# A change to a kernel

A Trainium2 kernel in raw Bass. Each change is traced through the code before it is run; then its result is given, and at the end why.

## The inputs

From the reference program:

~~~python
D_MODEL = 1024
BATCH = 1
SEQ = 256
DEPTH = 1
CHUNK = 64
CONV_CH = D_MODEL
CONV_K = 31
D_INNER = 2 * D_MODEL
HEAD_DIM = 64
N_HEADS = D_INNER // HEAD_DIM
N_GROUPS = 8
HEADS_PER_GROUP = N_HEADS // N_GROUPS
D_STATE = 128
SSM_CONV_K = 4
XBC_CH = D_INNER + 2 * N_GROUPS * D_STATE
FFN_HIDDEN = ((8 * D_MODEL // 3 + 255) // 256) * 256
RMS_EPS = 1e-6
LN_EPS = 1e-5
OFF_Z = 2 * CONV_CH
OFF_XBC = OFF_Z + D_INNER
OFF_DT = OFF_XBC + XBC_CH
OFF_GATE = OFF_DT + N_HEADS
IN_COLS = OFF_GATE + 2 * D_MODEL
LRU_HEADS = 16
LRU_HEAD_DIM = 64
D_LRU = LRU_HEADS * LRU_HEAD_DIM
SC_GROUPS = 8
SC_GROUP_DIM = 64
D_SC = SC_GROUPS * SC_GROUP_DIM
D_MIX = D_LRU + D_SC
D_IN = 2 * D_LRU + 3 * D_SC
LRU_CONV_WIDTH = 4
SC_CONV_WIDTH = 3
RG_C = 8.0
D_FF = 3 * D_MODEL
FFN_CONV_WIDTH = 3
EPS = 1e-6
_drawn_inputs = setup_inputs
def setup_inputs(seed=0):
    out = dict(first_inputs(seed))
    for name, value in second_inputs(seed + 1).items():
        if name != "x":
            out[name + "_2"] = value
    return out
def setup_inputs(seed=0):
    import zlib
    import numpy as np
    out = dict(_drawn_inputs(seed))
    spreads = {}
    factors = {'gate_b': 8.0,
     'glu_b': 4.783,
     'conv_ln_b': 5.726,
     'conv_pw_b': 3.452,
     'ssm_conv_b': 2.689,
     'norm1_g_2': 5.926,
     'lru_conv_b_2': 27.568,
     'lru_ba_2': 64.0,
     'lru_bx_2': 64.0,
     'norm2_g_2': 46.376,
     'final_g_2': 7.493}
    for name, (base, spread) in spreads.items():
        noise = np.random.default_rng([zlib.crc32(name.encode()), seed]).standard_normal(out[name].shape)
        drawn = base * np.exp(spread * noise) if base else spread * noise
        out[name] = jnp.asarray(drawn.astype(out[name].dtype))
    for name, factor in factors.items():
        out[name] = (out[name] * factor).astype(out[name].dtype)
    return out
~~~

## The kernel

This version passes the check below. Parts that the changes do not touch are left out, as marked.

~~~python
from contextlib import ExitStack
import numpy as np
import concourse.bass as bass
from concourse import mybir
F32 = mybir.dt.float32
F32R = mybir.dt.float32r
ALU = mybir.AluOpType
ACT = mybir.ActivationFunctionType
P = 128
T = 256
D = 1024
KD = D // P
TT = T // P
PIECE = 8 * P
RING = 8
LEAD = 6
PAIRS = RING // 2
CONV_K = 31
PAD = CONV_K - 1
GROUPS = 8
HEADS = 32
# ... lines 22 to 26 left out
KF = FFN // P
# ... lines 28 to 38 left out
GLU0 = 0
# ... lines 40 to 42 left out
GATES0 = LOOP0 + 8 * (GROUPS - 2)
TAIL0 = GATES0 + 2 * KD + 2
IN_AT, OUT_AT = (0, 1, 3, 4, 6, 7), (2, 5)
PW0 = TAIL0 + 2
MIX0 = PW0 + KD
UP1 = MIX0 + KD
DOWN1 = UP1 + 2 * KF
LRUX0 = DOWN1 + KF
# ... lines 51 to 66 left out
AT = {}
NPAR = 0
for _name, _n in PARAMS:
    AT[_name] = NPAR
# ... lines 71 to 75 left out
class Count:
    def __init__(self, sem):
        self.sem, self.n, self.turn = sem, 0, None
    def value(self):
        return self.n if self.turn is None else self.n + self.per * self.turn
    def up(self, instruction):
        instruction.then_inc(self.sem, 1)
        self.n += 1
        return self.value()
    def enter(self, turn, per):
        self.turn, self.per, self.start = turn, per, self.n
    def leave(self, turns):
        assert self.n - self.start == self.per, (self.n - self.start, self.per)
        self.n, self.turn = self.start + self.per * turns, None
def hybrid_kernel(nc, x_in, weights, params_in, w_dt, lru_w, consts, out):
    cs_dram = nc.dram_tensor("cs_dram", [HEADS + HPG, T], F32).ap()
    stack = ExitStack()
    with stack:
        def sb(name, shape, dt=F32, scope=stack):
            return scope.enter_context(nc.sbuf_tensor(name, shape, dt))
        def sem(name):
            return stack.enter_context(nc.semaphore(name))
# ... lines 98 to 101 left out
        h_hi = sb("h_hi", [P, KD, T], F32R)
        h_lo = sb("h_lo", [P, KD, T], F32R)
        par = sb("par", [P, NPAR])
# ... lines 105 to 109 left out
        scale = sb("scale", [P, TT])
# ... lines 111 to 117 left out
        acc = sb("acc", [P, KD, T], scope=s1)
        s1.close()
        s2 = ExitStack()
        conv_hi = sb("conv_hi", [P, KD, T], F32R, s2)
        conv_lo_pad = sb("conv_lo_pad", [P, KD * PAD], scope=s2)
        conv_lo = sb("conv_lo", [P, KD, T], F32R, s2)
# ... lines 124 to 127 left out
        gates = sb("gates", [P, 2 * KD, T], scope=s3)
# ... lines 129 to 140 left out
        wdt = sb("wdt", [P, KD, HEADS], scope=s3)
# ... lines 142 to 157 left out
        sp = sb("sp", [P, 8, KD], scope=s5)
# ... lines 159 to 164 left out
        A = [stack.enter_context(nc.psum_tensor(f"A{i}", [P, 512], F32)) for i in range(4)]
        B = stack.enter_context(nc.psum_tensor("B", [P, 4, 512], F32))
        sums = A[3][:, 0:TT]
        rstd = A[3][:, T:2 * T]
        A_SUMS, B_SUMS = (A[0], A[1]), (B[:, 0, :], B[:, 1, :])
        def acc_out(m):
            return B[:, m // 2, (m % 2) * T:(m % 2 + 1) * T]
        loaded = [sem(f"loaded{i}") for i in range(PAIRS)]
        x_loaded, const_loaded = sem("x_loaded"), sem("const_loaded")
        hi_ready, lo_ready, pieces_done = sem("hi_ready"), sem("lo_ready"), sem("pieces_done")
        pad_ready = sem("pad_ready")
        squares_ready, sums_ready = sem("squares_ready"), sem("sums_ready")
        mean_ready, scale_ready, rstd_ready = sem("mean_ready"), sem("scale_ready"), sem("rstd_ready")
        staged, stage_hi, operand_ready = sem("staged"), sem("stage_hi"), sem("operand_ready")
# ... lines 179 to 184 stand in the diff
        conv_ready, silu_ready = sem("conv_ready"), sem("silu_ready")
        cb_ready, cb_used, xt_ready, xdt_ready = sem("cb_ready"), sem("cb_used"), sem("xt_ready"), sem("xdt_ready")
        seg_ready, dec_ready, m_ready, y_ready, yz_ready = (
            sem("seg_ready"), sem("dec_ready"), sem("m_ready"), sem("y_ready"), sem("yz_ready"))
        ysq_ready, ynhi_ready, yn_ready = (
            sem("ysq_ready"), sem("ynhi_ready"), sem("yn_ready"))
        conv_sum_ready, centred, conv_norm, mix_drained = (
            sem("conv_sum_ready"), sem("centred"), sem("conv_norm"), sem("mix_drained"))
        x_new, lru_w_loaded, c_ready, sp_exp = sem("x_new"), sem("lru_w_loaded"), sem("c_ready"), sem("sp_exp")
        copied, xp_ready, bd_ready, bd_drained, a_ready, m2_ready, mult_ready, gelu_ready = (
            sem("copied"), sem("xp_ready"), sem("bd_ready"), sem("bd_drained"), sem("a_ready"), sem("m2_ready"),
            sem("mult_ready"), sem("gelu_ready"))
        sc_copied, tap_ready, conv2_ready = sem("sc_copied"), sem("tap_ready"), sem("conv2_ready")
        out_ready, stored = sem("out_ready"), sem("stored")
        def col(name, c, n=1):
            return par[:, AT[name] + c:AT[name] + c + n]
# ... lines 201 to 204 left out
        def _(sp_):
            sp_.dma_start(x[:, :, :], x_in).then_inc(x_loaded, 16)
            sp_.dma_start(par[:, :], params_in).then_inc(const_loaded, 16)
            sp_.dma_start(cst[:, :], consts).then_inc(const_loaded, 16)
            sp_.dma_start(wdt[:, :, :], w_dt).then_inc(const_loaded, 16)
# ... lines 210 to 227 left out
        def _(pool):
            nc.gpsimd.memset(half[:, :], -0.5).then_inc(pad_ready, 1)
            nc.gpsimd.memset(zero[:, :].bitcast(F32), 0.0).then_inc(pad_ready, 1)
            nc.gpsimd.memset(v[:, :, 0:PAD], 0.0).then_inc(pad_ready, 1)
            nc.gpsimd.memset(ubuf[:, :, 0:SSM_K - 1], 0.0).then_inc(pad_ready, 1)
            pool.wait_ge(pad_ready, 4)
            def rsqrt(n):
                pool.wait_ge(mean_ready, n)
                nc.gpsimd.tensor_tensor(scale[:, :], moment[:, :], half[:, :], ALU.pow).then_inc(scale_ready, 1)
            def split_lo(p, turn=0):
                s = p % RING
                pool.wait_ge(hi_ready, p + 1 + 8 * turn)
                nc.gpsimd.tensor_tensor(w_lo[:, s, :], raw[:, s, :], w_hi[:, s, :].bitcast(F32),
                                        ALU.subtract).then_inc(lo_ready, 1)
            rsqrt(1)
            pool.wait_ge(lo_ready, LEAD)
            for p in range(GLU0 + LEAD, TURN0 + LEAD):
                split_lo(p)
            for p in range(TURN0, LOOP0):
                split_lo(p + LEAD)
                if p == TURN0 + 4:
                    rsqrt(2)
            with pool.Fori(0, GROUPS - 2) as i:
                for n in range(8):
                    split_lo(LOOP0 + n + LEAD, i)
                    if n == 5:
# ... lines 254 to 262 stand in the diff
            pool.wait_ge(lo_ready, LRUX0 + LEAD)
            for p in range(LRUX0, OUT2):
                split_lo(p + LEAD)
            for n in range(15, 17):
                rsqrt(n)
        @block.tensor
        def _(pe):
            mm = nc.tensor.matmul
            def tile(slot, j, hi, lo, dst, first, last, free=False):
                wh = w_hi[:, slot, j * P:(j + 1) * P]
                wl = w_lo[:, slot, j * P:(j + 1) * P]
# ... lines 274 to 283 stand in the diff
            def clear_accumulators():
                for b in range(4):
                    mm(B[:, b, :], zero[:, :], zero[:, :].unsqueeze(1).to_broadcast([P, 4, P]), start=True,
                       stop=False, skip_group_check=True)
            def square_sums(src, n0, banks=None):
                order = [(t, c) for c in range(KD) for t in range(TT)] if banks else \
                    [(t, c) for t in range(TT) for c in range(KD)]
                for t, c in order:
                    if t == 0:
                        pe.wait_ge(squares_ready, n0 + c + 1)
                    dst = banks[t][:, 0:1] if banks else sums[:, t:t + 1]
                    ins = mm(dst, src[:, c, t * P:(t + 1) * P], ones[:, 0:1], start=c == 0, stop=c == KD - 1)
                ins.then_inc(sums_ready, 1)
            def spread_scale(n):
                pe.wait_ge(scale_ready, n)
                for t in range(TT):
                    ins = mm(rstd[:, t * P:(t + 1) * P], scale[:, t:t + 1].to_broadcast([P, P]), ident, start=True,
                             stop=True)
                ins.then_inc(rstd_ready, 1)
# ... lines 303 to 321 stand in the diff
            for n, src in enumerate([dtw[0:HEADS, 0, 0:P], dtw[0:HEADS, 0, P:T], dtw[0:HEADS, 1, 0:P],
                                     dtw[0:HEADS, 1, P:T], dtw[0:HEADS, 2, 0:P]]):
                ins = nc.tensor.transpose(A[3][:, n * HEADS:(n + 1) * HEADS], src, ident[0:HEADS, 0:HEADS])
            ins.then_inc(tok_psum, 1)
            def ring_bank(o):
                return A[o % 3][:, 0:T]
            def single(p, o, turn=0, g=0):
                if o >= 3:
                    pe.wait_ge(drained, o - 2 + 6 * g)
                chunk_piece(p, turn, ring_bank(o), h_hi, h_lo)
            for o in range(6):
                single(SSM0 + o, o)
            def cb(g):
# ... lines 335 to 337 left out
                mm(A[3][:, T:T + P], gb[:, 0, P:T], gb[:, 1, P:T], start=True, stop=True).then_inc(cb_ready, 1)
# ... lines 339 to 363 left out
            def out_piece(p, turn, g, c):
                pe.wait_ge(lo_ready, p + 1 + 8 * turn)
# ... lines 366 to 368 left out
                ins.then_inc(pieces_done, 1)
# ... lines 370 to 380 left out
                    chain[s](0)
            with pe.Fori(0, GROUPS - 2) as i:
                group_turn(i + 1, LOOP0, i)
            g = GROUPS - 1
            for s in range(2 * KD):
                single(GATES0 + s + (s >= 2) + (s >= 4), 6 * GROUPS + s)
                if s in (1, 3):
# ... lines 388 to 402 stand in the diff
            for m in range(KD):
                if m < 3:
# ... lines 405 to 427 stand in the diff
                up_pair(UP1, j, 0, staged, STAGED_FFN1 + j - 1)
            with pe.Fori(1, UP1_TURNS) as i:
                for j in range(4):
                    up_pair(UP1, j, i, staged, i * 4 + (STAGED_FFN1 + j - 1))
            for j in range(UP1_TURNS * 4, KF):
                up_pair(UP1, j, 0, staged, STAGED_FFN1 + j - 1)
            def down_turns(p, turns, operand):
                with pe.Fori(0, turns) as i:
                    for m in range(KD):
                        pe.wait_ge(lo_ready, p + m + 1 + 8 * i)
                        if m == 0:
                            pe.wait_ge(operand_ready, i * 8 + (operand + 8))
# ... lines 440 to 443 left out
                        ins.then_inc(pieces_done, 1)
# ... lines 445 to 447 left out
            for n in range(DOWN1_REST * KD):
# ... lines 449 to 452 left out
                if m == 0:
                    pe.wait_ge(operand_ready, done1 + 2 * KD + k + 1)
                ins = tile(p % RING, n % 8, hid_hi[:, 2 * KD + k, :], hid_lo[:, 2 * KD + k, :], acc_out(m),
                           False, False, True)
                if n % 8 == 7:
                    ins.then_inc(pieces_done, 1)
# ... lines 459 to 462 left out
            ops = done1 + KF
            def block_gates(c):
                pe.wait_ge(xp_ready, c + 1)
                if c == 0:
                    pe.wait_ge(lru_w_loaded, 16)
                if c >= 2:
                    pe.wait_ge(bd_drained, c - 1)
                mm(B[:, 2 * (c % 2), 0:T], bd[:, c, 0, :], xp[:, c, 0:T], start=True, stop=True)
                mm(B[:, 2 * (c % 2) + 1, 0:T], bd[:, c, 1, :], xp[:, c, 0:T], start=True,
                   stop=True).then_inc(bd_ready, 1)
# ... lines 473 to 479 stand in the diff
                bank = [0, 1, 2, 3][n % 4]
                if n < 3:
                    pe.wait_ge(copied, KD)
                if n >= 4:
                    pe.wait_ge(staged, STAGED_SC + (n - 4) // 3 + 1)
                chunk_piece(SC0 + n, 0, A[bank][:, 0:T], h_hi, h_lo)
                if n == 0:
# ... lines 487 to 496 left out
            for n in range(KSC * KD):
# ... lines 498 to 501 left out
                if m == 0:
                    pe.wait_ge(operand_ready, ops + k + 1)
                ins = tile(p % RING, n % 8, sc_hi[:, k, :], sc_lo[:, k, :], acc_out(m), False, False, True)
                if n % 8 == 7:
                    ins.then_inc(pieces_done, 1)
            ops += KSC
            for m in range(KD):
                p = OUT2 + KSC + m
                pe.wait_ge(lo_ready, p + 1)
                for k in range(KD):
                    if m == 0:
                        pe.wait_ge(operand_ready, ops + k + 1)
                    ins = tile(p % RING, k, lru_hi[:, k, :], lru_lo[:, k, :], acc_out(m), False, False, True)
                ins.then_inc(pieces_done, 1)
# ... lines 516 to 520 left out
            for j in range(2, 4):
                up_pair(UP2, j, 0, pairs_drained, KD + j - 1)
            with pe.Fori(1, UP2_TURNS) as i:
                for j in range(4):
                    up_pair(UP2, j, i, pairs_drained, i * 4 + (KD + j - 1))
# ... lines 526 to 530 left out
        def _(act):
            F = nc.scalar.activation
            own = Count(act_steps)
            def split_hi(p, turn=0):
                if p >= PIECES:
                    return
                s = p % RING
                if p % 2 == 0:
                    act.wait_ge(loaded[s // 2], 16 * (p // RING + 1) + 16 * turn)
                if p >= RING:
                    act.wait_ge(pieces_done, p + 1 - RING + 8 * turn)
                F(w_hi[:, s, :], raw[:, s, :], ACT.Copy).then_inc(hi_ready, 1)
            def split_stage(n, dst, turn=0, per=0):
                act.wait_ge(staged, n + 1 + per * turn)
                F(dst, stage[:, n % 2, :], ACT.Copy).then_inc(stage_hi, 1)
            act.wait_ge(x_loaded, 16)
            for c in range(KD):
                F(acc[:, c, :], x[:, c, :], ACT.Square).then_inc(squares_ready, 1)
            for p in range(2):
                split_hi(p)
            for k in range(KD):
                act.wait_ge(staged, k + 1)
                F(h_hi[:, k, :], acc[:, k, :], ACT.Copy).then_inc(stage_hi, 1)
# ... lines 554 to 565 stand in the diff
                act.wait_ge(pieces_done, p + 1)
                if c >= 2:
                    act.wait_ge(pairs_drained, c - 1)
# ... lines 569 to 579 stand in the diff
                act.dma_start(csrow[:, :, :], src.partition_broadcast(P)).then_inc(csrow_loaded, 16)
            def drain_input(s, g, p, turn):
                act.wait_ge(pieces_done, p + 1 + 8 * turn)
                if s < 4:
                    F(ubuf[:, s, SSM_K - 1:], ring(s), ACT.Copy).then_inc(drained, 1)
                else:
                    F(zs[:, s - 4, :], ring(s), ACT.Silu).then_inc(drained, 1)
            def ring(o):
                return A[o % 3][:, 0:T]
            load_csrow(0)
            act.wait_ge(pad_ready, 4)
# ... lines 591 to 593 left out
            def silu_bc(g):
                for j in (0, 1):
                    act.wait_ge(conv_ready, 4 * g + (j + 1))
                    F(gb[:, j, :], gb[:, j, :], ACT.Silu).then_inc(silu_ready, 1)
            def silu_x(g):
                for j in (2, 3):
                    act.wait_ge(conv_ready, 4 * g + (j + 1))
                    F(gb[:, j, :], gb[:, j, :], ACT.Silu).then_inc(silu_ready, 1)
            def exponents(g):
# ... lines 603 to 608 left out
                act.wait_ge(act_steps, n)
                load_csrow(g + 1)
            def decays(g):
                F(dec[:, :, :], dec[:, :, :], ACT.Exp, scale=-1.0).then_inc(dec_ready, 1)
            def y_squares(g):
                act.wait_ge(yz_ready, g + 1)
                F(ysq[:, :, :], y[:, :, :], ACT.Square).then_inc(ysq_ready, 1)
            def yn_high(g):
                act.wait_ge(scale_read, g + 2)
                F(yn_hi[:, :, :], y[:, :, :], ACT.Copy).then_inc(ynhi_ready, 1)
            act.wait_ge(scale_read, 1)
            exponents(0)
            def group_turn(g, base, t, at, count):
# ... lines 622 to 627 left out
                drain_input(0, g, base + at[0], t)
                silu_x(g)
                split()
                drain_input(1, g, base + at[1], t)
# ... lines 632 to 635 left out
                drain_input(2, g, base + at[2], t)
                split()
                drain_input(3, g, base + at[3], t)
# ... lines 639 to 642 left out
                drain_input(4, g, base + at[4], t)
                exponents(g + 1)
                split()
                yn_high(g)
                drain_input(5, g, base + at[5], t)
                while left:
                    split()
            group_turn(0, TURN0, 0, range(6), 6)
            with act.Fori(0, GROUPS - 2) as i:
                own.enter(i, 3 * HPG)
                group_turn(i + 1, LOOP0, i, IN_AT, 8)
                own.leave(GROUPS - 2)
# ... lines 655 to 688 stand in the diff
                split_stage(staged_n + m, h_hi[:, m, :])
            staged_n += KD
            def copy_and_square(src, dst_copy, dst_square):
                if dst_copy is not None:
                    F(dst_copy, src, ACT.Copy).then_inc(act_steps, 1)
                    own.n += 1
                F(dst_square, src, ACT.Square).then_inc(squares_ready, 1)
            for m in range(KD):
                split_hi(MIX0 + m + LEAD)
                act.wait_ge(pieces_done, MIX0 + m + 1)
                copy_and_square(A[(72 + m) % 3][:, 0:T], m_wide[:, m, :], sq_wide[:, m, 0:T])
            def residual_squares(n):
                for c in range(KD):
                    act.wait_ge(x_new, n + c + 1)
                    F(sq_wide[:, c, 0:T], x[:, c, :], ACT.Square).then_inc(squares_ready, 1)
# ... lines 704 to 707 left out
            def ffn_pair(p, turn, n, dst, dyn):
                split_hi(p + LEAD, turn)
                act.wait_ge(pieces_done, p + 1 + 8 * turn)
                F(stage2[:, (p // 2) % 2, :], A[(p // 2) % 2 * 2][:, 0:T], ACT.Silu).then_inc(gate_ready, 1)
                split_hi(p + 1 + LEAD, turn)
                act.wait_ge(staged, n + 1)
                F(dst, stage[:, (p // 2) % 2, :], ACT.Copy).then_inc(stage_hi, 1)
# ... lines 715 to 723 left out
            for m in range(KD):
                act.wait_ge(pieces_done, DOWN1 + 2 * KD + (DOWN1_REST * (m | 1) + DOWN1_REST - 1) // 8 + 1)
# ... lines 726 to 728 left out
            act.wait_ge(act_steps, n)
            F(sp[:, 1, :], sp[:, 0, :], ACT.Exp, scale=-1.0).then_inc(sp_exp, 1)
# ... lines 731 to 734 left out
            def lru_gates(c):
                act.wait_ge(bd_ready, c + 1)
                F(rg[:, c, :], B[:, 2 * (c % 2), 0:T], ACT.Sigmoid, bias=col("lru_ba_2", c)).then_inc(act_steps, 1)
                own.n += 1
                F(ig[:, c, :], B[:, 2 * (c % 2) + 1, 0:T], ACT.Sigmoid, bias=col("lru_bx_2", c)).then_inc(bd_drained, 1)
            for c in range(KD):
                split_hi(LRUX0 + c + LEAD)
                act.wait_ge(pieces_done, LRUX0 + c + 1)
                if c >= 2:
                    act.wait_ge(xp_ready, c - 1)
                F(u2[:, c % 2, LRU_K - 1:], A[c % 3][:, 0:T], ACT.Copy).then_inc(copied, 1)
                if c >= 1:
                    lru_gates(c - 1)
            for n in range(3 * KSC):
                split_hi(SC0 + n + LEAD)
                k, j = n // 3, n % 3
                if j == 0:
                    act.wait_ge(pieces_done, SC0 + n + 1)
                    if k >= 2:
                        act.wait_ge(staged, STAGED_SC + k - 1)
                    F(stage2[:, k % 2, :], A[n % 4][:, 0:T], ACT.Copy).then_inc(sc_copied, 1)
# ... lines 756 to 759 left out
                if 2 <= n < 6:
                    act.wait_ge(c_ready, 1)
                    act.wait_ge(bd_drained, KD)
                    for c in range(2 * n - 4, 2 * n - 2):
                        last = own.up(F(a_t[:, c, :], rg[:, c, :], ACT.Exp, scale=sp[:, 7, c:c + 1]))
                        F(th[:, c, :], rg[:, c, :], ACT.Tanh, scale=sp[:, 7, c:c + 1]).then_inc(act_steps, 1)
                        own.n += 1
                if n == 5:
                    act.wait_ge(act_steps, own.n)
                    F(rg[:, :, :], a_t[:, :, :], ACT.Square).then_inc(a_ready, 1)
                if n == 7:
                    act.wait_ge(m2_ready, 1)
                    F(th[:, :, :], th[:, :, :], ACT.Sqrt, scale=-1.0).then_inc(mult_ready, 1)
            staged_n += KSC
            for c in range(KD):
                split_hi(LRUG0 + c + LEAD)
                act.wait_ge(pieces_done, LRUG0 + c + 1)
                if c >= 2:
                    act.wait_ge(staged, staged_n + c - 1)
                F(stage2[:, c % 2, :], A[c % 4][:, 0:T], ACT.Gelu_apprx_tanh).then_inc(gelu_ready, 1)
# ... lines 780 to 787 left out
            def hid2_high(n, b):
                act.wait_ge(staged, n + (staged_n + 1))
                at = slice(n, n + 1) if isinstance(n, int) else bass.ds(n, 1)
                F(hid_hi[:, at, :].rearrange("p a t -> p (a t)"), stage[:, b, :], ACT.Copy).then_inc(stage_hi, 1)
            def gelu2(n, b):
                act.wait_ge(conv2_ready, n + 1)
                F(tap[0][:, b, :], tap[0][:, b, :], ACT.Gelu_apprx_tanh).then_inc(gelu_ready, 1)
            def ffn2_pair(j, i, first=False):
# ... lines 796 to 798 left out
                for half_ in range(2):
                    act.wait_ge(pieces_done, p + half_ + 1 + 8 * i)
# ... lines 801 to 804 left out
                    F(tap[half_][:, b, :], A[2 * b + half_][:, 0:T], ACT.Identity, scale=w2).then_inc(tap_ready, 1)
# ... lines 806 to 823 left out
        def _(dve):
            V = nc.vector
            own = Count(dve_steps)
            def after(value):
                dve.wait_ge(dve_steps, value)
            def split_lo(p, turn=0):
                if p >= PIECES:
                    return
                s = p % RING
                dve.wait_ge(hi_ready, p + 1 + 8 * turn)
                V.tensor_tensor(w_lo[:, s, :], raw[:, s, :], w_hi[:, s, :].bitcast(F32), ALU.subtract).then_inc(lo_ready, 1)
            def operand_low(n, src, hi, lo):
                dve.wait_ge(stage_hi, n + 1)
                V.tensor_tensor(lo, src, hi.bitcast(F32), ALU.subtract).then_inc(operand_ready, 1)
# ... lines 838 to 843 left out
            def taps(c, ks, bias=None, fresh=True):
# ... lines 845 to 853 left out
                for n, k in enumerate(ks):
                    dst = parts[n % 2]
# ... lines 856 to 865 left out
            def more_taps(c, ks):
                taps(c, ks, fresh=False)
            def add_parts(c, first=False):
                dyn = not isinstance(c, int)
                a = acc[:, bass.ds(c, 1), :].rearrange("p a t -> p (a t)") if dyn else acc[:, c, :]
                if first:
                    own.up(V.tensor_tensor(a, part[:, 0], part[:, 1], ALU.add))
                    return
                n = own.up(V.tensor_tensor(part[:, 0], part[:, 0], part[:, 1], ALU.add))
                after(n)
                n = own.up(V.tensor_tensor(a, a, part[:, 0], ALU.add))
# ... lines 877 to 882 stand in the diff
                V.scalar_tensor_tensor(acc[:, k, :], x[:, k, :], col("mix_pre_g", k), rstd, ALU.mult,
# ... lines 884 to 921 stand in the diff
                dve.wait_ge(pieces_done, p + 2)
                dve.wait_ge(gate_ready, c + 1)
                V.scalar_tensor_tensor(v[:, c, PAD:], A[2 * (c % 2) + 1][:, 0:T], col("glu_b", c), stage2[:, c % 2, :],
                                       ALU.add, ALU.mult).then_inc(pairs_drained, 1)
# ... lines 926 to 931 stand in the diff
                dyn = not isinstance(g, int)
                def w(j, k):
                    at = (g * 4 + j) * SSM_K + k
                    return dcol("ssm_conv_w", at) if dyn else col("ssm_conv_w", at)
                last = {}
                for k in range(SSM_K):
                    for j in js:
                        src = ubuf[:, j, k:k + T]
                        if k == 0:
                            dve.wait_ge(drained, drained_n + j + 1)
# ... lines 942 to 953 left out
            def masked_scores(g):
                dve.wait_ge(cb_ready, g + 1)
                V.tensor_tensor(cbm[:, :], A[3][:, 0:3 * P], mask, ALU.mult).then_inc(cb_used, 1)
# ... lines 957 to 967 left out
            def y_gated(g):
# ... lines 969 to 975 left out
                dve.wait_ge(drained, g * 6 + 6)
# ... lines 977 to 988 left out
            def y_low(g):
                dve.wait_ge(ynhi_ready, g + 1)
                for c in range(2):
                    V.tensor_tensor(yn_lo[:, c, :], y[:, c, :], yn_hi[:, c, :].bitcast(F32),
                                    ALU.subtract).then_inc(yn_ready, 1)
            def group_turn(g, first=False):
                conv_inputs(g, (0, 1), g * 6)
                if not first:
                    y_low(g - 1)
                conv_inputs(g, (2, 3), g * 6)
                masked_scores(g)
# ... lines 1000 to 1010 stand in the diff
            with dve.Fori(0, GROUPS - 2) as i:
                own.enter(i, 4 * (SSM_K - 1) + len(LOOP_TAPS) + 2 + 2 + 1)
                group_turn(i + 1)
                own.leave(GROUPS - 2)
            g = GROUPS - 1
            group_turn(g)
            y_low(g)
            V.memset(part[:, 0], 0.0).then_inc(conv_sum_ready, 1)
            dve.wait_ge(sums_ready, 10)
            after(own.up(V.tensor_scalar(mean[:, :], A[3][:, 0:T], 1.0 / D, None, ALU.mult)))
            for c in range(KD):
                V.tensor_tensor(acc[:, c, :], acc[:, c, :], mean[:, :], ALU.subtract).then_inc(centred, 1)
            mean_of(11, D, LN_EPS).then_inc(mean_ready, 1)
            dve.wait_ge(rstd_ready, 10)
            for c in range(KD):
                V.scalar_tensor_tensor(acc[:, c, :], acc[:, c, :], col("conv_ln_g", c), rstd, ALU.mult,
                                       ALU.mult).then_inc(conv_norm, 1)
# ... lines 1028 to 1033 stand in the diff
                dve.wait_ge(pieces_done, PW0 + m + 1)
                n = own.up(V.tensor_tensor(stage2[:, 0, :], acc_out(m), gates[:, KD + m, :], ALU.mult))
                V.scalar_tensor_tensor(stage2[:, 1, :], A[(64 + m) % 3][:, 0:T], col("conv_pw_b", m), gates[:, m, :],
                                       ALU.add, ALU.mult).then_inc(mix_drained, 1)
                after(n)
                dve.wait_ge(mix_drained, m + 1)
                V.tensor_tensor(stage[:, m % 2, :], stage2[:, 0, :], stage2[:, 1, :], ALU.add).then_inc(staged, 1)
                operand_low(hi_n + m, stage[:, m % 2, :], h_hi[:, m, :], h_lo[:, m, :])
            staged_n += KD
            hi_n += KD
            def residual_norm(sums_n, norm_n, gain):
# ... lines 1045 to 1047 left out
                for c in range(KD + 1):
# ... lines 1049 to 1051 left out
                    if c:
                        after(last[c - 1])
                        V.tensor_tensor(x[:, c - 1, :], x[:, c - 1, :], m_wide[:, c - 1, :],
                                        ALU.add).then_inc(x_new, 1)
            def normed_operand(sums_n, norm_n, gain, hi_n):
# ... lines 1057 to 1060 left out
                for k in range(KD):
                    if k >= 2:
                        dve.wait_ge(operand_ready, hi_n + k - 1)
# ... lines 1064 to 1068 left out
            dve.wait_ge(squares_ready, 3 * KD)
# ... lines 1070 to 1073 left out
            dve.wait_ge(lo_ready, UP1 + LEAD)
            def ffn_pair(p, turn, pair, hi, lo):
                b = (p // 2) % 2
                split_lo(p + LEAD, turn)
                dve.wait_ge(pieces_done, p + 2 + 8 * turn)
                dve.wait_ge(gate_ready, pair + (KD + 1))
                V.tensor_tensor(stage[:, b, :], stage2[:, b, :], A[2 * b + 1][:, 0:T], ALU.mult).then_inc(staged, 1)
                split_lo(p + 1 + LEAD, turn)
                dve.wait_ge(stage_hi, pair + (hi_n + 1))
                V.tensor_tensor(lo, stage[:, b, :], hi.bitcast(F32), ALU.subtract).then_inc(operand_ready, 1)
            with dve.Fori(0, UP1_TURNS) as i:
                for j in range(4):
                    at = bass.ds(i * 4 + j, 1)
                    ffn_pair(UP1 + 2 * j, i, i * 4 + j, hid_hi[:, at, :].rearrange("p a t -> p (a t)"),
                             hid_lo[:, at, :].rearrange("p a t -> p (a t)"))
            for j in range(4 * UP1_TURNS, KF):
                ffn_pair(UP1 + 2 * j, 0, j, hid_hi[:, j, :], hid_lo[:, j, :])
            hi_n += KF
            staged_n += KF
            for p in range(DOWN1, LRUX0):
                split_lo(p + LEAD)
# ... lines 1095 to 1101 stand in the diff
            after(n)
            V.tensor_scalar(sp[:, 7, :], sp[:, 3, :], -RG_C, None, ALU.mult).then_inc(c_ready, 1)
            n = own.up(V.memset(u2[:, :, 0:LRU_K - 1], 0.0))
            after(n)
            normed_operand(15, 14, "norm1_g_2", hi_n)
            hi_n += KD
            staged_n += KD
            def lru_conv(c):
                dve.wait_ge(copied, c + 1)
                n = own.up(V.tensor_scalar(xp[:, c, 0:T], u2[:, c % 2, 0:T], col("lru_conv_w_2", c * LRU_K),
# ... lines 1112 to 1123 left out
            for n_ in range(3 * KSC):
                k, j = n_ // 3, n_ % 3
                if j == 1:
                    dve.wait_ge(sc_copied, k + 1)
                    dve.wait_ge(pieces_done, SC0 + n_ + 1)
# ... lines 1129 to 1140 left out
                if j == 2:
                    dve.wait_ge(pieces_done, SC0 + n_ + 1)
# ... lines 1143 to 1170 left out
            dve.wait_ge(lo_ready, OUT2 + LEAD)
            for p in range(OUT2, UP2):
                split_lo(p + LEAD)
            def add_accumulated(p_last):
                for m in range(KD):
                    dve.wait_ge(pieces_done, p_last + (m | 1) + 1)
                    V.tensor_tensor(x[:, m, :], x[:, m, :], acc_out(m), ALU.add).then_inc(x_new, 1)
# ... lines 1178 to 1186 left out
            def hid2_low(n, b):
                dve.wait_ge(stage_hi, n + (hi_n + 1))
                at = slice(n, n + 1) if isinstance(n, int) else bass.ds(n, 1)
                V.tensor_tensor(hid_lo[:, at, :].rearrange("p a t -> p (a t)"), stage[:, b, :],
                                hid_hi[:, at, :].rearrange("p a t -> p (a t)").bitcast(F32),
                                ALU.subtract).then_inc(operand_ready, 1)
            def ffn2_pair(j, i, first=False):
# ... lines 1194 to 1197 left out
                for k, half_ in ((1, 0), (1, 1), (0, 0), (0, 1)):
                    if k == 1:
                        dve.wait_ge(tap_ready, n * 2 + (half_ + 1))
# ... lines 1201 to 1253 left out
        for base in (xbc, 2 * D):
# ... lines 1255 to 1340 left out
~~~

## The check

Each version is built for the chip and then run in the instruction-level simulator with its race detector on. The run must end, and the outputs must be finite and agree with the reference within bounds. A version can fail by a data race, a semaphore race, a deadlock, NaN or inf, wrong values, a read of memory that it has not written, or a refusal by the build. The simulator fills memory that was never written with NaN and refuses most reads of bytes that still belong to an earlier tile.

## Change 1, to the kernel above

~~~diff
--- before.py
+++ after.py
@@ -179,6 +179,7 @@
         act_steps, dve_steps = sem("act_steps"), sem("dve_steps")
         dt_raw_ready, dt_raw_used, cs_ready, tok_psum, scale_read = (
             sem("dt_raw_ready"), sem("dt_raw_used"), sem("cs_ready"), sem("tok_psum"), sem("scale_read"))
+        gates_ready = sem("gates_ready")
         dt_abs, dt_exp = sem("dt_abs"), sem("dt_exp")
         cs_stored, csrow_loaded = sem("cs_stored"), sem("csrow_loaded")
         gate_ready, pairs_drained, drained = sem("gate_ready"), sem("pairs_drained"), sem("drained")
@@ -254,9 +255,9 @@
                         rsqrt(i + 3)
             for p in range(GATES0, UP1):
                 split_lo(p + LEAD)
-                if p == GATES0 + 7:
+                if p == GATES0 + 5:
                     rsqrt(GROUPS + 1)
-                if p == GATES0 + 14:
+                if p == GATES0 + 11:
                     rsqrt(10)
             for n in range(11, 15):
                 rsqrt(n)
@@ -274,10 +275,10 @@
                 mm(dst, wh, lo, start=first, stop=False, skip_group_check=free)
                 mm(dst, wh, hi, start=False, stop=False, skip_group_check=free)
                 return mm(dst, wl, hi, start=False, stop=last, skip_group_check=free)
-            def chunk_piece(p, turn, dst, hi, lo, operand=0):
+            def chunk_piece(p, turn, dst, hi, lo, operand=None):
                 pe.wait_ge(lo_ready, p + 1 + 8 * turn)
                 for k in range(KD):
-                    if operand:
+                    if operand is not None:
                         pe.wait_ge(operand_ready, operand + k + 1)
                     ins = tile(p % RING, k, hi[:, k, :], lo[:, k, :], dst, k == 0, k == KD - 1)
                 ins.then_inc(pieces_done, 1)
@@ -303,19 +304,19 @@
             pe.wait_ge(const_loaded, 48)
             square_sums(acc, 0, A_SUMS)
             spread_scale(1)
-            for k in range(KD):
-                pe.wait_ge(operand_ready, k + 1)
-                ins = mm(A[2][0:HEADS, 0:T], wdt[:, k, :], acc[:, k, :], start=k == 0, stop=k == KD - 1)
-            ins.then_inc(dt_raw_ready, 1)
-            pe.wait_ge(pad_ready, 4)
-            clear_accumulators()
             for c in range(KD):
                 for j in range(2):
                     if c >= 2:
                         pe.wait_ge(pairs_drained, c - 1)
-                    elif c == 1:
-                        pe.wait_ge(dt_raw_used, 1)
-                    chunk_piece(GLU0 + 2 * c + j, 0, A[2 * (c % 2) + j][:, 0:T], h_hi, h_lo)
+                    chunk_piece(GLU0 + 2 * c + j, 0, A[2 * (c % 2) + j][:, 0:T], h_hi, h_lo, 0 if c + j == 0 else None)
+                if c == 0:
+                    for k in range(KD):
+                        pe.wait_ge(operand_ready, k + 1)
+                        ins = mm(B[0:HEADS, 0, 0:T], wdt[:, k, :], acc[:, k, :], start=k == 0, stop=k == KD - 1)
+                    ins.then_inc(dt_raw_ready, 1)
+            pe.wait_ge(dt_raw_used, 1)
+            pe.wait_ge(pad_ready, 4)
+            clear_accumulators()
             pe.wait_ge(cs_ready, 1)
             pe.wait_ge(pairs_drained, KD)
             dtw = gates
@@ -388,15 +389,15 @@
                     out_piece(GATES0 + OUT_AT[s // 2], 0, g - 1, s // 2)
                 if s in chain:
                     chain[s](g)
-                if s == 8:
+                if s == 7:
                     pe.wait_ge(scale_read, GROUPS + 1)
                     pe.wait_ge(conv_sum_ready, 1)
                     for c in range(KD):
                         ins = mm(A[3][:, 0:T], ones, acc[:, c, :], start=c == 0, stop=c == KD - 1)
                     ins.then_inc(sums_ready, 1)
-                if s == 12:
+                if s == 10:
                     square_sums(v, KD)
-                if s == 2 * KD - 2:
+                if s == 11:
                     spread_scale(10)
             out_piece(TAIL0, 0, g, 0)
             out_piece(TAIL0 + 1, 0, g, 1)
@@ -405,23 +406,23 @@
                     pe.wait_ge(drained, 6 * GROUPS + 2 * KD - 2 + m)
                 else:
                     pe.wait_ge(mix_drained, m - 2)
-                chunk_piece(PW0 + m, 0, ring_bank(64 + m), conv_hi, conv_lo, KD if m == 0 else 0)
+                chunk_piece(PW0 + m, 0, ring_bank(64 + m), conv_hi, conv_lo, KD if m == 0 else None)
             for m in range(KD):
                 if m < 3:
                     pe.wait_ge(mix_drained, KD - 2 + m)
                 else:
                     pe.wait_ge(squares_ready, 2 * KD + m - 2)
-                chunk_piece(MIX0 + m, 0, ring_bank(72 + m), h_hi, h_lo, 2 * KD if m == 0 else 0)
+                chunk_piece(MIX0 + m, 0, ring_bank(72 + m), h_hi, h_lo, 2 * KD if m == 0 else None)
             square_sums(sq_wide, 2 * KD, B_SUMS)
             spread_scale(11)
             square_sums(sq_wide, 3 * KD, B_SUMS)
             spread_scale(12)
-            def up_pair(base, j, turn, read=None, n=None, first_operand=0):
+            def up_pair(base, j, turn, read=None, n=None, first_operand=None):
                 for half_ in range(2):
                     if n is not None:
                         pe.wait_ge(read, n)
                     chunk_piece(base + 2 * j + half_, turn, A[j % 2 * 2 + half_][:, 0:T], h_hi, h_lo,
-                                first_operand if half_ == 0 else 0)
+                                first_operand if half_ == 0 else None)
             up_pair(UP1, 0, 0, first_operand=3 * KD)
             up_pair(UP1, 1, 0)
             for j in range(2, 4):
@@ -473,7 +474,7 @@
             for c in range(KD):
                 if c >= 3:
                     pe.wait_ge(copied, c - 2)
-                chunk_piece(LRUX0 + c, 0, A[c % 3][:, 0:T], h_hi, h_lo, ops if c == 0 else 0)
+                chunk_piece(LRUX0 + c, 0, A[c % 3][:, 0:T], h_hi, h_lo, ops if c == 0 else None)
                 if c >= 1:
                     block_gates(c - 1)
             for n in range(3 * KSC):
@@ -554,12 +555,7 @@
             for p in range(2, LEAD):
                 split_hi(p)
             dtw = gates
-            act.wait_ge(dt_abs, 1)
-            n = own.up(F(dtw[0:HEADS, 4, :], dtw[0:HEADS, 3, :], ACT.Abs))
-            act.wait_ge(act_steps, n)
-            F(dtw[0:HEADS, 5, :], dtw[0:HEADS, 4, :], ACT.Exp, scale=-1.0).then_inc(dt_exp, 1)
             act.wait_ge(const_loaded, 48)
-            F(dtw[0:HEADS, 6, 0:1], par[0:HEADS, AT["a_log"]:AT["a_log"] + 1], ACT.Exp).then_inc(dt_exp, 1)
             for c in range(KD):
                 p = GLU0 + 2 * c
                 split_hi(p + LEAD)
@@ -569,11 +565,17 @@
                 F(stage2[:, c % 2, :], A[2 * (c % 2)][:, 0:T], ACT.Sigmoid,
                   bias=col("glu_b", KD + c)).then_inc(gate_ready, 1)
                 split_hi(p + 1 + LEAD)
-                if c == 3:
+                if c == 2:
+                    act.wait_ge(dt_abs, 1)
+                    n = own.up(F(dtw[0:HEADS, 4, :], dtw[0:HEADS, 3, :], ACT.Abs))
+                    act.wait_ge(act_steps, n)
+                    F(dtw[0:HEADS, 5, :], dtw[0:HEADS, 4, :], ACT.Exp, scale=-1.0).then_inc(dt_exp, 1)
+                    F(dtw[0:HEADS, 6, 0:1], par[0:HEADS, AT["a_log"]:AT["a_log"] + 1], ACT.Exp).then_inc(dt_exp, 1)
+                if c == 6:
                     act.wait_ge(cs_ready, 1)
                     act.dma_start(cs_dram[0:HEADS, :], dtw[0:HEADS, 1, :]).then_inc(cs_stored, 16)
                     act.dma_start(cs_dram[HEADS:, :], dtw[0:HPG, 1, :]).then_inc(cs_stored, 16)
-                    act.wait_ge(cs_stored, 32)
+            act.wait_ge(cs_stored, 32)
             def load_csrow(g):
                 at = slice(g * HPG, (g + 1) * HPG) if isinstance(g, int) else bass.ds(g * HPG, HPG)
                 src = cs_dram[at, :]
@@ -655,34 +657,40 @@
             g = GROUPS - 1
             act.wait_ge(csrow_loaded, 16 * (GROUPS + 1))
             silu_bc(g)
-            silu_x(g)
-            decays(g)
-            for s in range(2 * KD):
-                p = GATES0 + s + (s >= 2) + (s >= 4)
-                split_hi(p + LEAD)
-                act.wait_ge(pieces_done, p + 1)
-                F(gates[:, s, :], ring(s), ACT.Sigmoid, bias=col("gate_b", s)).then_inc(drained, 1)
-                if s in (1, 3):
-                    split_hi(p + 1 + LEAD)
-                if s == 4:
-                    y_squares(g)
-                if s == 7:
-                    yn_high(g)
-                if s == 10:
-                    for c in range(KD):
-                        act.wait_ge(centred, c + 1)
-                        F(v[:, c, 0:T], acc[:, c, :], ACT.Square).then_inc(squares_ready, 1)
-            for c in range(KD):
+            def conv_operand(c):
                 act.wait_ge(conv_norm, c + 1)
                 if c >= 2:
                     act.wait_ge(operand_ready, KD + c - 1)
                 n = own.up(F(stage[:, c % 2, :], acc[:, c, :], ACT.Silu, bias=col("conv_ln_b", c)))
                 act.wait_ge(act_steps, n)
                 F(conv_hi[:, c, :], stage[:, c % 2, :], ACT.Copy).then_inc(stage_hi, 1)
-                if c == 3:
-                    split_hi(TAIL0 + LEAD)
-                if c == 7:
-                    split_hi(TAIL0 + 1 + LEAD)
+            for s in range(2 * KD):
+                p = GATES0 + s + (s >= 2) + (s >= 4)
+                split_hi(p + LEAD)
+                act.wait_ge(pieces_done, p + 1)
+                F(gates[:, s, :], ring(s), ACT.Identity, bias=col("gate_b", s)).then_inc(drained, 1)
+                if s == 0:
+                    silu_x(g)
+                if s == 1:
+                    decays(g)
+                if s in (1, 3):
+                    split_hi(p + 1 + LEAD)
+                if s == 3:
+                    y_squares(g)
+                if s == 6:
+                    yn_high(g)
+                if s == 9:
+                    for c in range(KD):
+                        act.wait_ge(centred, c + 1)
+                        F(v[:, c, 0:T], acc[:, c, :], ACT.Square).then_inc(squares_ready, 1)
+                if s >= 12:
+                    conv_operand(2 * s - 24)
+                    conv_operand(2 * s - 23)
+            split_hi(TAIL0 + LEAD)
+            split_hi(TAIL0 + 1 + LEAD)
+            act.wait_ge(drained, 6 * GROUPS + 2 * KD)
+            for h in range(2):
+                F(gates[:, h * KD:(h + 1) * KD, :], gates[:, h * KD:(h + 1) * KD, :], ACT.Sigmoid).then_inc(gates_ready, 1)
             staged_n = KD
             for m in range(KD):
                 split_hi(PW0 + m + LEAD)
@@ -877,6 +885,8 @@
                 after(n)
             dve.wait_ge(x_loaded, 16)
             dve.wait_ge(const_loaded, 48)
+            split_lo(0)
+            split_lo(1)
             mean_of(1, D, RMS_EPS, A_SUMS).then_inc(mean_ready, 1)
             dve.wait_ge(rstd_ready, 1)
             for k in range(KD):
@@ -884,38 +894,46 @@
                                        ALU.mult).then_inc(staged, 1)
             for k in range(KD):
                 operand_low(k, acc[:, k, :], h_hi[:, k, :], h_lo[:, k, :])
-            for p in range(LEAD):
+            for p in range(2, LEAD):
                 split_lo(p)
-            def log1p_terms(e, t1, t2, t3, t4, dst):
+            def log1p_first(e, t1, t2, t3, t4):
                 after(own.up(V.tensor_scalar(t1, e, 2.0, None, ALU.add)))
                 after(own.up(V.reciprocal(t2, t1)))
                 after(own.up(V.tensor_tensor(t3, e, t2, ALU.mult)))
                 own.up(V.tensor_scalar(t1, t3, 2.0, None, ALU.mult))
                 after(own.up(V.tensor_tensor(t4, t3, t3, ALU.mult)))
                 after(own.up(V.tensor_scalar(t2, t4, 1.0 / 15, None, ALU.mult)))
-                for d in (13, 11, 9, 7, 5, 3):
+            def log1p_powers(t2, t4, ds):
+                for d in ds:
                     after(own.up(V.scalar_tensor_tensor(t2, t2, 1.0 / d, t4, ALU.add, ALU.mult)))
+            def log1p_last(t1, t2, dst):
                 after(own.up(V.scalar_tensor_tensor(dst, t2, 1.0, t1, ALU.add, ALU.mult)))
             dw = [gates[0:HEADS, j, :] for j in range(2 * KD)]
-            dve.wait_ge(dt_raw_ready, 1)
-            n = own.up(V.tensor_scalar(dw[3], A[2][0:HEADS, 0:T], par[0:HEADS, AT["dt_bias"]:AT["dt_bias"] + 1], None,
-                                       ALU.add))
-            after(n)
-            V.tensor_copy(dw[7], dw[3]).then_inc(dt_abs, 1)
-            own.up(V.memset(dw[8], 1.0))
-            V.memset(dw[9], 0.0).then_inc(dt_raw_used, 1)
-            dve.wait_ge(dt_exp, 1)
-            log1p_terms(dw[5], dw[10], dw[11], dw[12], dw[13], dw[14])
-            after(own.up(V.scalar_tensor_tensor(dw[0], dw[3], 0.0, dw[14], ALU.max, ALU.add)))
-            dve.wait_ge(dt_exp, 2)
-            after(own.up(V.tensor_scalar(dw[15], dw[0], dw[6][:, 0:1], -1.0, ALU.mult, ALU.mult)))
-            for t in range(TT):
-                own.up(V.tensor_tensor_scan(dw[1][:, t * P:(t + 1) * P], dw[8][:, 0:P], dw[15][:, t * P:(t + 1) * P],
-                                            0.0, ALU.mult, ALU.add))
-            after(own.value())
-            V.tensor_scalar(dw[2][:, 0:P], dw[1][:, 0:P], dw[1][:, P - 1:P], None,
-                            ALU.subtract).then_inc(cs_ready, 1)
-            GLU_TAPS, LOOP_TAPS = tuple(range(11)), tuple(range(11, CONV_K))
+            def step_sizes(part_n):
+                if part_n == 0:
+                    dve.wait_ge(dt_raw_ready, 1)
+                    after(own.up(V.tensor_scalar(dw[3], B[0:HEADS, 0, 0:T],
+                                                 par[0:HEADS, AT["dt_bias"]:AT["dt_bias"] + 1], None, ALU.add)))
+                    V.tensor_copy(dw[7], dw[3]).then_inc(dt_abs, 1)
+                    own.up(V.memset(dw[8], 1.0))
+                    V.memset(dw[9], 0.0).then_inc(dt_raw_used, 1)
+                if part_n == 1:
+                    dve.wait_ge(dt_exp, 1)
+                    log1p_first(dw[5], dw[10], dw[11], dw[12], dw[13])
+                if part_n == 2:
+                    log1p_powers(dw[11], dw[13], (13, 11, 9, 7, 5, 3))
+                if part_n == 3:
+                    log1p_last(dw[10], dw[11], dw[14])
+                    after(own.up(V.scalar_tensor_tensor(dw[0], dw[3], 0.0, dw[14], ALU.max, ALU.add)))
+                    dve.wait_ge(dt_exp, 2)
+                    after(own.up(V.tensor_scalar(dw[15], dw[0], dw[6][:, 0:1], -1.0, ALU.mult, ALU.mult)))
+                    for t in range(TT):
+                        own.up(V.tensor_tensor_scan(dw[1][:, t * P:(t + 1) * P], dw[8][:, 0:P],
+                                                    dw[15][:, t * P:(t + 1) * P], 0.0, ALU.mult, ALU.add))
+                    after(own.value())
+                    V.tensor_scalar(dw[2][:, 0:P], dw[1][:, 0:P], dw[1][:, P - 1:P], None,
+                                    ALU.subtract).then_inc(cs_ready, 1)
+            GLU_TAPS, LOOP_TAPS = tuple(range(9)), tuple(range(9, CONV_K))
             dve.wait_ge(pad_ready, 4)
             for c in range(KD):
                 p = GLU0 + 2 * c
@@ -926,6 +944,8 @@
                 dve.wait_ge(pairs_drained, c + 1)
                 taps(c, GLU_TAPS, col("conv_dw_b", c))
                 add_parts(c, True)
+                if 1 <= c <= 4:
+                    step_sizes(c - 1)
             dve.wait_ge(tok_psum, 1)
             V.tensor_copy(tok[:, :, :], A[3][:, 0:5 * HEADS].rearrange("p (a b) -> p a b", a=5)).then_inc(scale_read, 1)
             def conv_inputs(g, js, drained_n):
@@ -1000,11 +1020,11 @@
                 taps(g, LOOP_TAPS[:6])
                 x_by_dt(g)
                 decayed_scores(g)
-                more_taps(g, LOOP_TAPS[6:12])
+                more_taps(g, LOOP_TAPS[6:14])
                 y_gated(g)
-                more_taps(g, LOOP_TAPS[12:16])
+                more_taps(g, LOOP_TAPS[14:18])
                 y_mean(g)
-                more_taps(g, LOOP_TAPS[16:])
+                more_taps(g, LOOP_TAPS[18:])
                 add_parts(g)
                 y_normed(g)
             group_turn(0, True)
@@ -1028,6 +1048,7 @@
             for c in range(KD):
                 operand_low(KD + c, stage[:, c % 2, :], conv_hi[:, c, :], conv_lo[:, c, :])
             dve.wait_ge(pieces_done, PW0)
+            dve.wait_ge(gates_ready, 2)
             staged_n = KD
             hi_n = 2 * KD
             for m in range(KD):
@@ -1095,7 +1116,9 @@
             dve.wait_ge(squares_ready, 5 * KD)
             residual_norm(14, 13, "ffn_post_g")
             dve.wait_ge(sp_exp, 1)
-            log1p_terms(sp[:, 1, :], sp[:, 2, :], sp[:, 3, :], sp[:, 4, :], sp[:, 5, :], sp[:, 6, :])
+            log1p_first(sp[:, 1, :], sp[:, 2, :], sp[:, 3, :], sp[:, 4, :], sp[:, 5, :])
+            log1p_powers(sp[:, 3, :], sp[:, 5, :], (13, 11, 9, 7, 5, 3))
+            log1p_last(sp[:, 2, :], sp[:, 3, :], sp[:, 6, :])
             n = own.up(V.tensor_scalar(sp[:, 2, :], col("lru_lambda_2", 0, KD), -1.0, 0.0, ALU.mult, ALU.max))
             after(n)
             n = own.up(V.tensor_tensor(sp[:, 3, :], sp[:, 2, :], sp[:, 6, :], ALU.add))
~~~

### Trace

1. The diff, hunk by hunk.
   - New semaphore `gates_ready`.
   - Pool: `rsqrt(9)` moves to GATES0+5, and `rsqrt(10)` to GATES0+11.
   - `chunk_piece` and `up_pair`: the operand default becomes `None`, tested with `is not None`.
   - PE start: the dt matmuls move from before the GLU loop into it, after c=0. Their output moves from A[2] to `B[0:HEADS, 0, 0:T]`, and `clear_accumulators` goes after the loop.
   - PE gates loop: mean sums at s=7, square sums at s=10, spread at s=11.
   - ACT GLU loop: Abs and Exp of dt at c=2, and the cs store at c=6 with its wait after the loop.
   - ACT tail: Identity for the gates, work moved to new s values, `conv_operand` at s>=12, and two wide in-place Sigmoids.
   - DVE start: early `split_lo(0)` and `split_lo(1)`. The dt chain becomes `step_sizes`, run after c=1..4. GLU taps go from 11 to 9, so loop taps go from 20 to 22.
   - DVE group turn: new slice bounds 14 and 18. DVE tail: a wait on `gates_ready`. The log1p helper is split in three.

2. Early splits. DVE `split_lo(0)` waits `hi_ready` 1. ACT issues `split_hi(0)` and `split_hi(1)` after the x squares, and for p<8 these wait only on `loaded`. No wait leads back to DVE. `lo_ready` reaches 1 and 2, then 3..6 from `range(2, LEAD)`. Pool still waits `lo_ready` 6 before its own splits, so the increments stay ordered.

3. Operand default. Piece 0 now gets `operand=0` and waits `operand_ready` 1..8. Piece 1 gets `None` and runs after piece 0 on PE. Later first pieces still pass KD, 2*KD, 3*KD and ops. This closes.

4. Banks at the start. Piece 0 writes A[0], which held square sums. DVE read those before `mean_ready` 1, which precedes the scale, rstd and every `operand_ready`. Piece 3 writes A[3], which holds rstd. The last rstd reader is the eighth `staged` write. `operand_ready` 8 waits `stage_hi` 8, which waits `staged` 8, so the bank is free.

5. B[:,0,:] for dt. The matmul starts with `start=k == 0`. DVE reads it in `step_sizes(0)` after `dt_raw_ready` 1, and that read is closed by `after(own.up(...))` before the memset that raises `dt_raw_used`. PE waits `dt_raw_used` 1 before clearing. Output on partitions 0..31 with 256 columns is legal. The PSUM side is ordered.

6. The other operand of the moved matmul is `acc[:, k, :]`, k=0..7. Who writes `acc` next? DVE does, in the GLU loop: `add_parts(c, True)` does `own.up(V.tensor_tensor(a, part[:, 0], part[:, 1], ALU.add))` with a = `acc[:, c, :]`. Before the change DVE waited `dt_raw_ready` 1 ahead of that loop, so every PE read of acc was over. That wait now stands in `step_sizes(0)`, reached after c=1.

7. Run c=0. PE: piece 0, piece 1 (`pieces_done` 2), then dt k=0 reading `acc[:, 0, :]`. DVE: `wait_ge(pieces_done, p + 2)` = 2, `wait_ge(gate_ready, 1)`, v write, own `pairs_drained` 1, nine taps, then the write of `acc[:, 0, :]`. `pieces_done` 2 rides on the last matmul of piece 1, which is before the dt matmuls. `gate_ready` 1 needs only `pieces_done` 1. The waits printed in this c=0 body are `pieces_done`, `gate_ready` and `pairs_drained`, and none follows a dt matmul. Part of `taps` is left out, but it is unchanged code and its waits were not needed for this. Nothing printed orders PE's read of `acc[:, 0, :]` before DVE's write.

8. Could time alone hold it? Nine taps of 256 columns are long beside the first dt matmul, so the value probably comes out right. The Trainium skill (The Big Picture) says that engines run in parallel and synchronise only through semaphores, so duration is not an order.

9. Run c=1. DVE waits `pieces_done` 4, and pieces 2 and 3 follow the dt matmuls on PE. The skill's TensorE page says matmuls complete in program order. So `acc[:, 1, :]` and later slices are written after all dt reads. Only c=0 is open.

10. dt chain waits. DVE after c=1 raises `dt_abs`; ACT at c=2 waits for it after `gate_ready` 3; DVE after c=2 waits `dt_exp` 1; `dt_exp` 2 is met in part 3; `cs_ready` 1 rises after c=4; ACT waits it at c=6. ACT reaches c=6 needing `pieces_done` 13, and PE's c=6 needs `pairs_drained` 5, available from DVE's c=4 body before `step_sizes(3)`. No cycle. PE's transposes of dtw still wait `cs_ready` 1.

11. Taps. 9+22 = 31. `own.enter` takes `len(LOOP_TAPS)`, and the slices give 6+8+4+4 = 22, all even, so alternation of the two parts is kept.

12. Tail waits. Pool at GATES0+5 needs `hi_ready` for piece GATES0+11, which ACT makes at s=3 before `y_squares`. Pool at GATES0+11 needs GATES0+17, made at s=9 ahead of the `centred` waits. ACT at s=9 waits `centred`, needing PE's s=7 sums; PE s=7 needs drains only through s=4. PE s=10 needs drains through s=7, already issued. The `chain` positions are left out; PE can reach s=9 before ACT's `yn_high` at s=6 returns.

13. Gates. ACT waits `drained` 64 before the in-place Sigmoids, and DVE waits `gates_ready` 2 before multiplying. The bias was added in the Identity pass. This is sound.

14. Weighing. The count, bank and deadlock suspicions close on the printed lines. The `acc[:, 0, :]` read-then-write pair across PE and DVE at c=0 has no ordering edge, on any schedule, and it comes early in the run. A detector working from semaphore order should report it before any output is compared. The forecast is a data race.

Verdict before the run: it fails with a data race (chance of passing: 12 in 100).

### Result

The version failed with a data race.

~~~text
RaceCondition: Single-core race (core 0)
WRITE(acc) without proper synchronization with prior op READ(acc) which is PE instruction #67, but this WRITE is only synchronized with PE instructions through #66.
Prior Instruction I-473 :  PE Matmult wait:S[operand_ready]>=1 out=[dt.float32@B_set:[[2048, 32], [1, 256]]] in=[dt.float32@acc_set:[[2048, 128], [1, 256]], dt.float32@wdt_set:[[256, 128], [1, 32]]] start_tensor_calc=True stop_tensor_calc=False tile_size=(128, 32) tile_position=(0, 0) 
Current Instruction I-7085 : DVE TensorTensor wait:S[dve_steps]>=9 out=[dt.float32@acc_set:[[2048, 128], [1, 256]]] in=[dt.float32@part_set:[[512, 128], [1, 256]], dt.float32@part_set+256:[[512, 128], [1, 256]]] op=AluOpType.add  update:S[dve_steps]++1
~~~

## Trying a fix

Steps 6 and 7 found this fault. PE instruction #67 is the first moved dt matmul, reading `acc[:, 0, :]` after `operand_ready` 1. The TensorTensor is `add_parts(0, True)`, ordered only through #66, the last matmul behind `pieces_done` 2. A wait on `dt_raw_ready` must precede that write.

~~~diff
--- before.py
+++ after.py
@@ -944,4 +944,6 @@
                 dve.wait_ge(pairs_drained, c + 1)
                 taps(c, GLU_TAPS, col("conv_dw_b", c))
+                if c == 0:
+                    dve.wait_ge(dt_raw_ready, 1)
                 add_parts(c, True)
                 if 1 <= c <= 4:
~~~

`dt_raw_ready` rises on the last dt matmul, so every PE read of `acc` precedes the first GLU write. PE reaches that matmul needing only `operand_ready` 8, which DVE raised before the loop, so no cycle forms and no count changes. The later wait in `step_sizes(0)` remains and is already met. What could still fail is a fault hidden behind this one, likely in the reordered gates tail, where the `chain` positions are left out. Chance of passing: 85 in 100.

The patched version passed the check.

The run confirms that the added wait cures the race and leaves no fault in the checked run; the patched version was not run on a chip. It gives up only the overlap of the dt matmuls with the c=0 add. "every PE read of `acc`" is too wide, since the tail's mean sums read it later. "needing only `operand_ready` 8" omits `const_loaded` 48, `squares_ready` 8, `scale_ready` 1 and `lo_ready` 1 and 2, all of which are met before DVE enters the loop.

## Why change 1 failed

In the passing kernel, `dve.wait_ge(dt_raw_ready, 1)` stood ahead of the whole GLU loop and so protected every slice of `acc`.

The rule comes from the Trainium skill (The Big Picture): unsynchronised concurrent access to the same memory is a real hazard. The order is missing on a chip too. The nine taps would likely hide it there (not run).

The trace in hindsight. Steps 6 and 7 decided it. Step 6's "every PE read of acc was over" is too wide, because the tail's mean sums read `acc` later; it holds for the dt reads. Step 9's claim that only c=0 is open rests on the printed wait for `pieces_done` 4. The patch does not test it, because its wait at c=0 also stands ahead of every later write by DVE. The pass also shows no deadlock in the waits of steps 10 and 12, and no fault that the check finds in the bank, tap and gate changes of steps 5, 11 and 13, though no run tested those hunks alone. Step 7 rested partly on the left-out body of `taps`, and the message bears it out. Step 12 rested partly on the left-out `chain`, so step 14's "close on the printed lines" is too strong for deadlock. The end of step 12 is false: at s=7 PE waits `conv_sum_ready` 1, which DVE raises only after `y_low(g)` has waited `ynhi_ready` 8. ACT's `yn_high` at s=6 raises that count, so PE cannot reach s=9 before it completes.

To carry over. When instructions are moved later on one engine, or the wait for their completion is moved later on another, list the later writers of their operands as well as the later users of their output. Check for each one on another engine, from the first loop trip, that a wait ahead of it, directly or through a chain of waits, counts an increment ordered after the moved accesses.
